# A change to a kernel

A Trainium2 kernel in raw Bass. Each change is traced through the code before it is run; then its result is given, and at the end why.

## The inputs

From the reference program:

~~~python
D_MODEL = 1024
BATCH = 1
SEQ = 512
DEPTH = 2
GRID_W = 64
CTX_LEN = 256
N_EVEN = (DEPTH + 1) // 2
N_ODD = DEPTH // 2
RMS_EPS = 1e-6
POOL_WIDTH = D_MODEL // 2
POOL_WINDOWS = (2, 4, 8, 16)
POOL_GROUP = POOL_WIDTH // len(POOL_WINDOWS)
HG_WIDTH = D_MODEL // 2
HG_HEAD_DIM = 128
HG_HEADS = HG_WIDTH // HG_HEAD_DIM
HG_CHUNK = 64
AB_IN = POOL_WIDTH + 5 * HG_WIDTH
AB_MIX = POOL_WIDTH + HG_WIDTH
ATT_HEAD_DIM = 128
ATT_HEADS = D_MODEL // ATT_HEAD_DIM
ATT_KV_HEADS = 2
ATT_GROUP = ATT_HEADS // ATT_KV_HEADS
ATT_IN = (ATT_HEADS + 2 * ATT_KV_HEADS) * ATT_HEAD_DIM
Q_BLOCK = 128
ROPE_THETA = 10000.0
FFN_HIDDEN = ((8 * D_MODEL + 3 * 256 - 1) // (3 * 256)) * 256
F32 = jnp.float32
N_A_LAYERS = DEPTH // 2
N_B_LAYERS = DEPTH - N_A_LAYERS
GATED_NORM_EPS = 1e-5
SSM_EXPAND = 2
SSM_D_INNER = SSM_EXPAND * D_MODEL
SSM_HEAD_DIM = 64
SSM_N_HEADS = SSM_D_INNER // SSM_HEAD_DIM
SSM_N_GROUPS = 8
SSM_D_STATE = 128
SSM_CONV = 4
SSM_CHUNK = 128
FFN_DIM = 2816
def setup_inputs(seed=0):
    out = dict(first_inputs(seed))
    for name, value in second_inputs(seed + 1).items():
        if name != "x":
            out[name + "_2"] = value
    return out
def setup_inputs(seed=0):
    import zlib
    import numpy as np
    out = dict(_drawn_inputs(seed))
    spreads = {}
    factors = {'norm_g': 2.796,
     'hg_lower': 8.0,
     'hg_onorm_g': 8.0,
     'att_qnorm_g': 8.0,
     'att_knorm_g': 8.0,
     'a_norm_2': 4.427,
     'ssm_conv_b_2': 4.906,
     'ssm_d_2': 200.0,
     'ssm_norm_2': 6.759,
     'kv_norm_2': 8.0,
     'b_norm_2': 8.0,
     'ffn_norm_2': 6.104}
    for name, (base, spread) in spreads.items():
        noise = np.random.default_rng([zlib.crc32(name.encode()), seed]).standard_normal(out[name].shape)
        drawn = base * np.exp(spread * noise) if base else spread * noise
        out[name] = __import__('jax').numpy.asarray(drawn.astype(out[name].dtype))
    for name, factor in factors.items():
        out[name] = (out[name] * factor).astype(out[name].dtype)
    return out
~~~

## The kernel

This version passes the check below. Parts that the changes do not touch are left out, as marked.

~~~python
import numpy as np
import concourse.bass as bass
from concourse import mybir
from contextlib import ExitStack
P = 128
D = 1024
ND = D // P
TL, TC = 512, 256
TA = TL + TC
HID = 2816
NH = HID // P
EPS = 1e-6
GEPS = 1e-5
RAW, SPL = 4, 2
KC = 11
# ... lines 16 to 19 left out
LEVELS = (1, 2, 4, 8, 16, 32, 64)
DI = 2048
NG = 8
NSH = 32
SCALE = float(P) ** -0.5
# ... lines 25 to 32 left out
NVEC = _n
# ... lines 34 to 42 left out
def upto(taken, n, seed=0):
    return taken[0], taken[1] + n + seed
class Counts:
    def __init__(self, make):
        self.make, self.sems, self.at = make, {}, {}
    def take(self, name, n):
        if name not in self.sems:
            self.sems[name], self.at[name] = self.make(name), 0
        base = self.at[name]
        self.at[name] += n
        return self.sems[name], base
def build(nc, xT, ctxT, cvec, vecs, cst, ada0n, ada0, ada1, w_ab_in, w_ab_out, w_pool, w_f0u, w_f0d, w_att_in, w_att_out,
          w_f1u, w_f1d, w_ssm, w_dt, w_ssm_out, w_kv, w_q, w_o, w_f2u, w_f2d, w_f3u, w_f3d, out):
    f32, f32r = mybir.dt.float32, mybir.dt.float32r
    ALU, ACT, AX = mybir.AluOpType, mybir.ActivationFunctionType, mybir.AxisListType
    ctx = ExitStack()
    with ctx:
# ... lines 60 to 69 left out
        K = 1024
# ... lines 71 to 77 left out
        w_raw = [seq(f"w_raw{i}", [P, KC, P]) for i in range(RAW)]
# ... lines 79 to 81 left out
        vec = seq("vec", [P, NVEC])
        ones = seq("ones", [P, P])
        ident = seq("ident", [P, P])
# ... lines 85 to 87 left out
        epsv = seq("epsv", [P, 4])
        small = seq("small", [P, 64])
        rstd = seq("rstd", [P, TL])
        o_xc = o
        xc = seq("xc", [P, ND, TC])
        A0 = 0
        two = [ctx.enter_context(nc.psum_tensor(f"two{i}", [P, 1024], f32)) for i in range(4)]
        ps = [two[i // 2][:, 512 * (i % 2):512 * (i % 2) + 512] for i in range(8)]
# ... lines 96 to 101 left out
        def arena(name, shape, off, dt=f32):
            t = at(name, shape, A0 + off, dt)
            assert made[name][1] <= A0 + ARENA, name
            return t
# ... lines 106 to 113 left out
        c_hi = arena("c_hi", [P, ND, TC], 32 * K, f32r)
        c_lo = arena("c_lo", [P, ND, TC], 40 * K, f32r)
        cnt = Counts(lambda n: ctx.enter_context(nc.semaphore(n)))
        raw_ready = [cnt.take(f"raw_ready{i}", 0)[0] for i in range(RAW)]
        split_done = cnt.take("split_done", 0)[0]
        hi_done = cnt.take("hi_done", 0)[0]
# ... lines 120 to 127 left out
        def astep(ins):
            steps["act"] += 1
            ins.then_inc(act_step, 1)
            nc.scalar.wait_ge(act_step, steps["act"])
        def vstep(ins):
            steps["dve"] += 1
            ins.then_inc(dve_step, 1)
            nc.vector.wait_ge(dve_step, steps["dve"])
        sent = {}
        def sig(eng, ins, taken, n=1):
            sent[taken] = sent.get(taken, 0) + n
            ins.then_inc(taken[0], n)
            eng.wait_ge(*upto(taken, sent[taken]))
        progress = {"chunk": 0, "tile": 0, "phase_in": 0}
        phases = []
        class Phase:
            def __init__(self):
                phases.append(self)
            def sp(self, sp): pass
            def pool(self, pool): pass
# ... lines 148 to 156 left out
        third = (arena("third_hi", [P, 8, P], 132 * K, f32r), arena("third_lo", [P, 8, P], 136 * K, f32r))
        fourth = (arena("fourth_hi", [P, 8, P], 128 * K, f32r), arena("fourth_lo", [P, 8, P], 140 * K, f32r))
        fourth0 = (arena("fourth0_hi", [P, 8, P], 140 * K, f32r), arena("fourth0_lo", [P, 8, P], 90 * K, f32r))
        fifth = (arena("fifth_hi", [P, 8, P], 48 * K, f32r), arena("fifth_lo", [P, 8, P], 52 * K, f32r))
# ... lines 161 to 166 stand in the diff
            def dve(self, dve, i, q): pass
            def pe(self, pe, i, n): pass
            def pe_between(self, pe, i, n, part, k): pass
# ... lines 170 to 177 stand in the diff
                self.seam_peel = tuple(sorted({1, 2, *peel})) if self.quad else None
                self.side, self.gate_ctx, self.early, self.free_k = side or Side(), gate_ctx, early, free_k
                self.spl = 2 * SPL if hi_act else SPL
                self.w, self.tiles, self.parts, self.kt, self.rhs, self.t = w, tiles, parts, kt, rhs, t
                self.ctx_rhs, self.ctx_from = ctx_rhs, ctx_from
                self.evac_act, self.evac_dve, self.gate, self.gate_k, self.rows = evac_act, evac_dve, gate, gate_k, rows
                self.table, self.hi_act, self.gate_c = table, hi_act, gate_c or gate_k
                self.chunk0, self.tile0 = progress["chunk"], progress["tile"]
                progress["chunk"] += tiles * parts
# ... lines 187 to 200 left out
            def sp(self, sp):
                def turn(i, a):
                    for j in range(RAW):
# ... lines 204 to 210 stand in the diff
                self.loops(sp, turn, self.seam_peel)
            def pool(self, pool):
                def turn(i, a):
                    seam = self.quad and isinstance(i, int)
                    for at_, j in enumerate((*range(SPL, RAW), *range(SPL)) if seam and i == 0 else range(RAW)):
                        s = j % self.spl
                        c = self.chunk0 // RAW
# ... lines 218 to 223 stand in the diff
                            pool.wait_ge(chunk_done, self.chunk0 + SPL)
                        elif seam and i == 1 and j < SPL:
# ... lines 226 to 231 left out
                        if not self.hi_act or a == 0:
                            nc.gpsimd.tensor_scalar(hi[:, 0:self.kt], w_raw[j][:, 0:self.kt], 1.0, 1.0, ALU.mult, ALU.mult).then_inc(hi_done, 1)
                        pool.wait_ge(hi_done, self.chunk0 + RAW * i + at_ + 1)
                        if seam and n == SPL - 1 and self.own_after:
                            pool.wait_ge(*self.own_after)
                        if seam and n == RAW:
                            pool.wait_ge(*self.gate_k(self.kt - 1))
                        nc.gpsimd.tensor_tensor(lo[:, 0:self.kt], w_raw[j][:, 0:self.kt], hi[:, 0:self.kt].bitcast(f32), ALU.subtract).then_inc(split_done, 1)
# ... lines 240 to 247 left out
            def pe(self, pe):
# ... lines 249 to 252 left out
                def first_pair():
# ... lines 254 to 256 left out
                    for rhs, out_ in sides:
                        for k in range(self.kt):
                            hi, lo = rhs(k)
                            pe.wait_ge(*(self.gate_k if rhs is self.rhs else self.gate_c)(k))
                            for n in range(SPL):
                                nc.tensor.matmul(out_(n), w_hi[n][:, k], hi, start=k == 0, stop=False)
                                nc.tensor.matmul(out_(n), w_hi[n][:, k], lo, start=False, stop=False)
# ... lines 264 to 269 stand in the diff
                        hi, lo = self.rhs(k)
                        for n in tiles:
# ... lines 272 to 274 left out
                            last = nc.tensor.matmul(self.out(n), w_l[:, k], hi, start=False, stop=k == self.kt - 1)
# ... lines 276 to 283 left out
                def turn(i, a):
# ... lines 285 to 292 left out
                    for n in range(SPL if head else 0, self.per):
                        bank = self.bank(n)
                        pe.wait_ge(mm_free, self.tile0 + self.per * i + n + 1 + NBANK - self.per)
                        if isinstance(i, int) and i == 0 and n == 0 and self.first_after:
                            pe.wait_ge(mm_free, self.tile0 + 1 + NBANK - self.per + self.first_after)
                        both = self.ctx_rhs is not None and self.per * a + n >= self.ctx_from
                        first_tile = self.early is not None and not head and isinstance(i, int) and i == 0 and n == 0
                        for part in range(self.parts):
# ... lines 301 to 306 left out
                            for half, (rhs, dst) in enumerate(((self.rhs, ps[bank][:, 0:self.t]),) + (
# ... lines 308 to 310 left out
                                for k in range(self.kt):
                                    kk = part * self.kt + k
                                    hi, lo = rhs(kk)
                                    if first_tile:
                                        pe.wait_ge(*self.early.tile_ready(k))
# ... lines 316 to 362 left out
        class OutGemm(Phase):
# ... lines 364 to 374 left out
                self.chunk0, self.tile0 = progress["chunk"], progress["tile"]
# ... lines 376 to 390 left out
            def sp(self, sp):
                for c in range(ND * self.parts):
# ... lines 393 to 395 left out
                    src = self.w[self.parts * t + part:self.parts * t + part + 1].rearrange("o p k f -> (o p) k f")
# ... lines 397 to 494 left out
            def __init__(self, t=TL, acc=None, bufs=None, bank=6, name="sq", between=(), so_far=None):
                self.n, self.bank, self.between, self.so_far = t, bank, between, so_far
                self.acc, self.bufs = wk[0] if acc is None else acc, wk[2:4] if bufs is None else bufs
                self.sq_ready, self.sq_added, self.sq_summed = cnt.take(f"{name}_ready", ND), cnt.take(f"{name}_added", ND - 2), cnt.take(f"{name}_summed", 1)
                self.done = upto(self.sq_summed, 1)
# ... lines 500 to 523 left out
            def __init__(self):
                self.sum = SquareSum()
                self.rstd_ready = cnt.take("rstd_ready", 1)
                self.done = upto(self.rstd_ready, 1)
# ... lines 528 to 545 left out
            def __init__(self, gain, acc=None, bufs=None):
                self.sum = SquareSum(acc=acc, bufs=bufs, between=(1, 2))
                self.rstd_ready = cnt.take("rstd_ready", 1)
                self.done = upto(self.rstd_ready, 1)
                self.gain, self.added, self.scaled = gain, cnt.take("x_added", ND), cnt.take("x_scaled", ND)
                self.hi, self.product = cnt.take("h_hi_ready", ND), None
# ... lines 552 to 582 left out
        x_sum2 = arena("x_sum2", [P, TL], 144 * K)
        class SeamTail:
# ... lines 585 to 633 left out
            def dve(self, g, dve, t):
# ... lines 635 to 641 left out
                if 0 < t <= end:
                    dve.wait_ge(*upto(self.crossed, t + 1))
                    ins = nc.vector.tensor_tensor(self.cross_acc[:] if t == end else self.cross_so_far, self.cross_so_far, dst, ALU.add)
# ... lines 645 to 742 left out
        rstd_c = arena("rstd_c", [P, TC], 128 * K)
        class BothSeamTail(SeamTail):
            def __init__(self, gain, next_gain, shift):
                super().__init__(gain, next_gain, shift)
                self.csum = SquareSum(TC, csq[2], csq, 7, "csq")
                self.c_rstd = cnt.take("c_rstd", 1)
# ... lines 749 to 778 left out
            def __init__(self, dst, t, r=None):
                self.dst, self.t, self.sum = dst, t, SquareSum(t)
                self.r = (rstd if r is None else r)[:, 0:t]
                self.rstd_ready = cnt.take("rstd_ready", 1)
                self.done = upto(self.rstd_ready, 1)
# ... lines 784 to 799 left out
        class Rms(Phase):
# ... lines 801 to 808 left out
            def act(self, act):
# ... lines 810 to 816 left out
                act.wait_ge(s, b + self.nt)
                astep(nc.scalar.activation(self.dst[:, 0:self.t], ps[6][:, 0:self.t], ACT.Ln, scale=1.0 / self.count,
                                           bias=epsv[:, self.eps:self.eps + 1]))
                sig(nc.scalar, nc.scalar.activation(self.dst[:, 0:self.t], self.dst[:, 0:self.t], ACT.Exp, scale=-0.5), self.rstd_ready)
            def pe(self, pe):
                for k in range(self.nt):
                    pe.wait_ge(self.sq_ready[0], self.sq_ready[1] + k + 1)
# ... lines 824 to 831 stand in the diff
                self.scaled, self.hi_ready, self.lo_ready = cnt.take("scaled", nt), cnt.take("h_hi_ready", nt), cnt.take("h_lo_ready", nt)
                self.done = (self.lo_ready[0], self.lo_ready[1] + nt)
            def tile_ready(self, k):
                return (self.lo_ready[0], self.lo_ready[1] + k + 1)
            def dve(self, dve):
                dve.wait_ge(*self.rms.done)
                if self.gate:
                    dve.wait_ge(*self.gate)
                for k in range(self.nt + 1):
# ... lines 841 to 843 left out
                    if k >= 1:
                        q = k - 1
                        dve.wait_ge(self.hi_ready[0], self.hi_ready[1] + q + 1)
                        src, hi = self.bufs[q % 2][:, 0:self.t], self.hi(q).bitcast(f32)
                        if self.shift:
                            ins = nc.vector.scalar_tensor_tensor(self.lo(q), src, self.shift(q), hi, ALU.add, ALU.subtract)
                        else:
                            ins = nc.vector.tensor_tensor(self.lo(q), src, hi, ALU.subtract)
                        sig(nc.vector, ins, self.lo_ready)
            def act(self, act):
                for k in range(self.nt):
# ... lines 855 to 860 stand in the diff
                self.x, self.y, self.nt, self.t, self.gain, self.rms, self.gate = xt, yt, nt, t, gain, rms, gate
                self.scaled, self.added = cnt.take("y_scaled", nt), cnt.take("x_added", nt)
            def ready(self, k):
                return (self.added[0], self.added[1] + k + 1)
            def dve(self, dve):
                dve.wait_ge(*(self.rms.done if self.rms else self.gate))
# ... lines 867 to 881 left out
            def __init__(self, name, off):
                self.raw = [arena(f"{name}_raw{i}", [P, D], off + 4 * K * i) for i in range(2)]
                self.c = arena(f"{name}_c", [P, 2, D], off + 8 * K)
                self.junk = [arena(f"{name}_junk{i}", [P, D], off + (16 + 4 * i) * K) for i in range(2)]
        class AdaC(Phase):
            def __init__(self, bufs, gate):
                super().__init__()
                self.bufs, self.gate = bufs, gate
                self.c_in, self.c_ready = cnt.take("c_in", 32), cnt.take("c_ready", 1)
            def sp(self, sp):
                if self.gate:
                    sp.wait_ge(*self.gate)
                for v in range(2):
                    sp.dma_start(self.bufs.c[:, v], cvec[v:v + 1, :].to_broadcast([P, D])).then_inc(self.c_in[0], 16)
# ... lines 896 to 898 left out
            def dve(self, dve):
                dve.wait_ge(*upto(self.c_ready, 1))
        class AdaRows:
            def __init__(self, w, layer, bufs):
                self.w, self.layer, self.bufs, self.m0, self.col = w, layer, bufs, 32 * layer, 16 - 16 * layer
# ... lines 904 to 906 left out
            def chunk(self, dve, n, pairs, j):
                dve.wait_ge(ada_in[j], 16 * (pairs + 1))
                for v in range(2):
                    dve.wait_ge(ada_used, 4 + 2 * (self.m0 + n) + v - 1)
                    nc.vector.scalar_tensor_tensor(self.bufs.junk[v][:], self.bufs.raw[j][:], 1.0, self.bufs.c[:, v], ALU.mult, ALU.mult,
                                                   accum_out=mods[self.layer][:, v, bass.ds(self.col + n, 1)]).then_inc(ada_used, 1)
        class AdaTurns:
            def __init__(self, rows, first, per, until):
                self.rows, self.first, self.per, self.until = rows, first, per, until
# ... lines 916 to 928 left out
            def __init__(self, w, tail):
                self.w, self.tail = w, tail
                self.row_in = [cnt.take(f"row_in{i}", 16 * 12) for i in range(4)]
                self.used = cnt.take("row_used", 96)
                self.c_in, self.c_ready = cnt.take("row_c_in", 32), cnt.take("row_c_ready", 1)
                self.scaled, self.added = cnt.take("y_scaled", ND), cnt.take("x_added", ND)
                self.done = upto(self.used, 96)
# ... lines 936 to 989 left out
            def __init__(self, gain, shift):
                self.gain, self.shift = gain, shift
                self.sq, self.sum, self.c_rstd = cnt.take("c_sq", 1), cnt.take("c_sum", 1), cnt.take("c_rstd", 1)
                self.scaled, self.hi, self.lo = cnt.take("c_norm", ND), cnt.take("c_hi_ready", ND), cnt.take("c_lo_ready", ND)
                self.done = upto(self.lo, ND)
# ... lines 995 to 1022 left out
        class LatChainSide(Side):
# ... lines 1024 to 1074 left out
            def pe(self, pe, i, n):
                if (i, n) == (7, 1):
                    pe.wait_ge(*upto(self.folded, ND))
                    nc.tensor.matmul(ps[6][:], ones[:], self.acc, start=True, stop=True).then_inc(self.sum[0], 1)
        class CtxChainSide(Side):
            def __init__(self, add_gain, tail, gain, shift):
                self.add_gain, self.tail, self.gain, self.shift = add_gain, tail, gain, shift
                self.scaled, self.added = cnt.take("y_scaled", ND), cnt.take("x_added", ND)
                self.sq, self.sum, self.c_rstd = cnt.take("c_sq", 1), cnt.take("c_sum", 1), cnt.take("c_rstd", 1)
                self.norm, self.hi, self.lo = cnt.take("c_norm", ND), cnt.take("c_hi_ready", ND), cnt.take("c_lo_ready", ND)
                self.done = upto(self.lo, ND)
# ... lines 1086 to 1102 left out
            def act(self, act, i, n):
                if (i, n) == (0, 1):
                    act.wait_ge(*upto(self.added, ND))
                    nc.scalar.activation(ch_sq[:, :, :], xc[:, :, :], ACT.Square, scale=1.0 / 32).then_inc(self.sq[0], 1)
                    nc.scalar.preload_act_table_set(LN_EXP)
                if (i, n) == (0, 3):
                    act.wait_ge(*upto(self.sum, 1))
                    astep(nc.scalar.activation(rstd_c[:], ps[6][:, 0:TC], ACT.Ln, bias=epsv[:, 0:1]))
                    nc.scalar.activation(rstd_c[:], rstd_c[:], ACT.Exp, scale=-0.5).then_inc(self.c_rstd[0], 1)
                if (i, n) in ((1, 0), (1, 1)):
                    for k in range(4 * n, 4 * n + 4):
                        act.wait_ge(*upto(self.norm, k + 1))
                        nc.scalar.activation(c_hi[:, k], wk[k % 2][:, 0:TC], ACT.Identity, bias=self.shift(k)).then_inc(self.hi[0], 1)
            def pe(self, pe, i, n):
                if (i, n) == (0, 2):
                    pe.wait_ge(*upto(self.sq, 1))
                    for k in range(ND):
# ... lines 1120 to 1190 stand in the diff
                    last = nc.vector.tensor_tensor(sums[:, v], ps[4][:, 0:32].rearrange("p (n v) -> p v n", v=2)[:, v], V("ada_b", 0, 16), ALU.add)
                vstep(last)
                for v in range(2):
# ... lines 1194 to 1200 stand in the diff
                self.layer, self.a, self.b, self.gates, self.gate = layer, a, b, gates, gate
                self.ready = cnt.take("mods_ready", 1)
                self.done = upto(self.ready, 1)
# ... lines 1204 to 1221 left out
        def z_evac_act(g, act, i, a):
# ... lines 1223 to 1227 left out
            for n in range(4):
# ... lines 1229 to 1234 left out
                if a >= 2 and n >= 2:
# ... lines 1236 to 1239 left out
                    nc.scalar.activation(f, f, ACT.Identity, scale=omlv[:, d:d + 1], bias=lbv[:, d:d + 1]).then_inc(f_ready[0], 1)
# ... lines 1241 to 1245 left out
            def __init__(self):
                super().__init__()
                self.val = loaded(2)
                self.diff, self.lb = cnt.take("lb_diff", 1), cnt.take("lb_ready", 1)
# ... lines 1250 to 1261 left out
        class Windows:
            def __init__(self, edges):
                self.edges = edges
                self.ready = cnt.take("pool_y", 4)
            def dve(self, g, dve, turn):
# ... lines 1267 to 1272 left out
                for w in (2 * turn, 2 * turn + 1):
# ... lines 1274 to 1276 left out
                    src = 2
                    for j in range(w + 1):
# ... lines 1279 to 1281 left out
                        src = dst
# ... lines 1283 to 1299 left out
        t_end = lambda b, d: small[:, 32 + 12 * b + 6 * d:38 + 12 * b + 6 * d]
        t_ends = lambda b: small[:, 32 + 12 * b:44 + 12 * b].rearrange("p (d c) -> p d c", d=2)
        mix_hi = [arena(f"mix_hi{k}", [P, TA], (48 + 3 * (k if k < 4 else 8 + 4 * (k - 4))) * K, f32r) for k in range(8)]
        mix_lo = [arena(f"mix_lo{k}", [P, TA], (48 + 3 * (4 + k if k < 3 else 10 if k == 3 else 9 + 4 * (k - 4))) * K, f32r) for k in range(8)]
        TAIL_POOL = {2: (0,), 3: (1,), 4: (2, 3)}
# ... lines 1305 to 1310 stand in the diff
            def pe_between(self, pe, i, n, part, k):
                at_ = ((1, 0, 6), (1, 1, 5), (2, 0, 2), (2, 0, 6), (2, 1, 4), (3, 0, 1), (3, 0, 6))
                if isinstance(i, int) and i == 5 and (n, part, k) in at_:
                    hg.level(pe, 0, at_.index((n, part, k)))
        class Hgrn(Phase):
# ... lines 1316 to 1429 left out
            def pe(self, pe):
                open_slot = lambda *use: self.open_slot(pe, *use)
                level = lambda h, l: self.level(pe, h, l)
                def turned(dst, src, n):
# ... lines 1434 to 1469 left out
                def tail_sum(t):
                    open_slot("sum", t)
                    dst, sq = self.slot("sum", t), z[:, 10 + 4 * t]
# ... lines 1473 to 1523 left out
            def joined(self, act, h, l):
# ... lines 1525 to 1531 left out
                if l:
                    act.wait_ge(*upto(self.k_stepped, 7 * h + l))
                    src, scale, bias = both(hg_kk[h % 2][:, 0], LEVELS[l], TA), 1.0, 0.0
                else:
                    src, scale, bias = both(z[:, 9 + 4 * h], 1, TA), -1.0, ones[:, 0:1]
# ... lines 1537 to 1541 left out
            def block(self, act, h, l):
                half, src = LEVELS[l], self.chunks("level", h, l)
# ... lines 1544 to 1563 left out
            def act(self, act):
# ... lines 1565 to 1570 left out
                for h in range(HEADS + 1):
# ... lines 1572 to 1600 left out
                    sq = z[:, 10 + 4 * t]
# ... lines 1602 to 1744 left out
            def __init__(self, t, hi_buf, lo_buf):
                self.t, self.hi_buf, self.lo_buf = t, hi_buf, lo_buf
                self.silu, self.gated, self.hi = cnt.take("silu_ready", NH), cnt.take("swiglu_gated", NH), cnt.take("hid_hi_ready", NH)
# ... lines 1748 to 1776 left out
        class HeadSide(Side):
            def __init__(self, heads, chain, tables_free):
                self.heads, self.chain, self.val, self.tables_free = heads, chain, loaded(2), tables_free
                n = len(heads)
                self.head_sq, self.head_sum, self.head_rstd = cnt.take("head_sq", n), cnt.take("head_sum", n), cnt.take("head_rstd", n)
                self.product = None
                self.last_q = max(m for m, (_, t, _) in enumerate(heads) if t == TL)
            def sums(self, m):
# ... lines 1785 to 1893 left out
            def __init__(self, gate):
                super().__init__()
                self.gate, self.val = gate, loaded(2)
# ... lines 1897 to 1902 left out
            def __init__(self, dst, tiles, classes, val, total, tail):
                self.classes = classes
                self.dst, self.tiles, self.val = dst, tiles, val
                self.scaled, self.tail = cnt.take("scaled", total), tail
                self.swapped, self.turned, self.roped = cnt.take("rope_swapped", tiles), cnt.take("rope_parts", 2 * tiles), cnt.take("roped", tiles)
# ... lines 1908 to 1937 left out
            def __init__(self, gain):
                self.gain, self.free = gain, cnt.take("h_free", ND - 1)
                self.scaled, self.hi, self.lo = cnt.take("x_scaled", ND), cnt.take("h_hi_ready", ND), cnt.take("h_lo_ready", ND)
# ... lines 1941 to 1985 left out
            def __init__(self, pairs):
                self.groups = [pairs[i:i + 4] for i in range(0, len(pairs), 4)]
                n = len(self.groups)
                self.turned, self.copied = cnt.take("turned", n), cnt.take("turned_copied", n)
                self.done, self.attention = upto(self.copied, n), None
# ... lines 1991 to 2092 left out
                        nc.vector.tensor_tensor(self.heads[h]["lo"], ps[6 + h % 2][:], self.heads[h]["hi"].bitcast(f32), ALU.subtract).then_inc(self.lo[0], 1)
# ... lines 2094 to 2308 left out
            def __init__(self, tail):
                self.tail, self.scaled = tail, cnt.take("scaled", 32)
                self.first, self.tap, self.out = cnt.take("conv_first", 32), cnt.take("conv_tap", 2 * 32), cnt.take("conv_out", 32)
# ... lines 2312 to 2367 left out
        class DtSide(Side):
# ... lines 2369 to 2434 left out
            def dve(self, dve, i, n):
# ... lines 2436 to 2438 left out
                bias = vec[0:NSH, a:a + 1]
# ... lines 2440 to 2482 left out
        class Ssd(Phase):
# ... lines 2484 to 2486 left out
                self.w_z, self.chunk0, self.tile0 = product.w, progress["chunk"], progress["tile"]
# ... lines 2488 to 2502 left out
            def sp(self, sp):
                for m in range(2 * NG):
                    n = self.chunk0 + m
                    sp.wait_ge(split_done, n + 1)
                    src = self.w_z[32 + m:33 + m].rearrange("o p k f -> (o p) k f")
# ... lines 2508 to 2667 left out
            def act(self, act):
# ... lines 2669 to 2705 left out
                def rounded(g):
                    for t in range(2):
                        act.wait_ge(*upto(self.scaled, 2 * g + t + 1))
                        nc.scalar.copy(ssm_hi[2 * g + t][:], s_out[t][:]).then_inc(self.hi[0], 1)
# ... lines 2710 to 2737 left out
            def dve(self, dve):
# ... lines 2739 to 2800 left out
                for g in range(NG):
# ... lines 2802 to 2822 left out
                    for k in range(4):
                        if k == 2 and g + 1 < NG:
                            gates(g)
                        for t in range(2):
# ... lines 2827 to 2829 left out
                            if k == 0:
                                dve.wait_ge(*upto(self.e_ready, 2 * g + t + 1))
                                dve.wait_ge(*upto(self.yo, 2 * g + t + 1))
                                ins = nc.vector.tensor_tensor(e, e, ps[6][:], ALU.mult)
                            elif k == 1:
                                dve.wait_ge(*upto(self.yd, 4 * g + 2 * t + 2))
                                ins = nc.vector.tensor_tensor(e, e, ps[4 + t][:], ALU.add)
                            elif k == 2:
                                ins = nc.vector.scalar_tensor_tensor(e, x_, vec[:, a + 2 * g + t:a + 2 * g + t + 1], e, ALU.mult, ALU.add)
                            else:
                                dve.wait_ge(*upto(self.z_gated, 2 * g + t + 1))
                                ins = nc.vector.tensor_tensor(x_, e, z_gate[(2 * g + t) % 4][:], ALU.mult)
# ... lines 2842 to 2846 left out
            def __init__(self, layer, tail):
                self.layer, self.tail, self.scaled = layer, tail, cnt.take("scaled", 2 * NH)
                self.first, self.tap = cnt.take("conv_first", 2 * NH), cnt.take("conv_tap", 4 * NH)
                self.silu, self.gated, self.hi = cnt.take("silu_ready", NH), cnt.take("swiglu_gated", NH), cnt.take("hid_hi_ready", NH)
# ... lines 2851 to 2888 left out
        class Load(Phase):
            def __init__(self):
                super().__init__()
            def sp(self, sp):
                sp.dma_start(vec[:], vecs).then_inc(const_in, 16)
                a, w = CST["ident"]
                sp.dma_start(ident[:], cst[:, a:a + w]).then_inc(const_in, 16)
            def dve(self, dve):
# ... lines 2897 to 2899 left out
                for sem_, n in SEEDS:
                    if n and sem_ is not mm_free and sem_ is not chunk_done and sem_ is not split_done:
# ... lines 2902 to 2907 left out
            def pool(self, pool):
                pool.sem_inc(split_done, RAW)
# ... lines 2910 to 2913 left out
        class Store(Phase):
            def __init__(self, rms):
                super().__init__()
                self.rms, self.scaled = rms, cnt.take("out_scaled", ND)
            def dve(self, dve):
                dve.wait_ge(*self.rms.done)
# ... lines 2920 to 2927 left out
        xt, xct = lambda k: x[:, k], lambda k: xc[:, k]
        yt, yct = lambda k: y[:, k], lambda k: yc[:, k]
        hhi, hlo = lambda k: h_hi[:, k], lambda k: h_lo[:, k]
        hrhs = lambda k: (h_hi[:, k], h_lo[:, k])
        crhs = lambda k: (c_hi[:, k], c_lo[:, k])
        hcrhs = lambda k: (h_hi[:, k, 0:TC], h_lo[:, k, 0:TC])
        always = lambda k: (const_in, 32)
        gain = lambda v, q, l=0: lambda k: gains[l][:, v, q, k:k + 1]
        shift = lambda v, q, l=0: lambda k: mods[l][:, v, 24 * q + k:24 * q + k + 1]
# ... lines 2937 to 2945 stand in the diff
        hp = HgPrep()
        wins = Windows(hp.val)
        turns0 = AdaTurns(rows0, 0, 8, 4)
        def first_mixer_dve(g, dve, i, a):
# ... lines 2950 to 2952 left out
                wins.dve(g, dve, a - 4)
# ... lines 2954 to 2960 stand in the diff
        gm = OutGemm(w_ab_out, 1, 8, lambda k: (mix_hi[k][:, LAT], mix_lo[k][:, LAT]), tail, ctx_rhs=lambda k: (mix_hi[k][:, CTX], mix_lo[k][:, CTX]),
                     k_gate=lambda k: upto(hg.pool_lo, 4) if k < 4 else upto(hg.mix_lo, k - 3), banks=(0, 1, 4), ctx_banks=(2, 3, 5), led=2, third=third, third_free=upto(hg.o_ready, HEADS - 1))
# ... lines 2963 to 2966 left out
        def ffn_add(up, down, ap, evac, tail, early=None, first_after=0):
            g = Gemm(up, 2 * NH, 1, 8, hrhs, evac_act=evac.act, evac_dve=evac.dve, gate_k=ap and ap.tile_ready, table=ACT.Silu, early=early,
                     own=(third, fourth, fifth) if ap else (), own_after=ap and ap.total_begun, first_after=first_after)
# ... lines 2970 to 2973 left out
        gu = Gemm(w_f0u, 2 * NH, 1, 8, hrhs, evac_act=sw.act, evac_dve=sw.dve, gate_k=tail.tile_ready, table=ACT.Silu, side=rows1, peel=tuple(range(1, 11)),
                  own=(third, fourth0, fifth), own_after=tail.total_begun)
# ... lines 2976 to 3022 left out
        def conv_ffn(layer, up, down, before, r, first_after=0):
# ... lines 3024 to 3099 left out
def kernel(**inp):
# ... lines 3101 to 3103 left out
    def chunks(w, kt, order=None):
# ... lines 3105 to 3109 left out
    def cols(v):
# ... lines 3111 to 3164 left out
~~~

## The check

Each version is built for the chip and then run in the instruction-level simulator with its race detector on. The run must end, and the outputs must be finite and agree with the reference within bounds. A version can fail by a data race, a semaphore race, a deadlock, NaN or inf, wrong values, a read of memory that it has not written, or a refusal by the build. The simulator fills memory that was never written with NaN and refuses most reads of bytes that still belong to an earlier tile.

## Change 1, to the kernel above

~~~diff
--- before.py
+++ after.py
@@ -161,6 +161,8 @@
         LAG = 2
         class Side:
             def sp(self, sp, i, j): pass
+            def pool(self, pool): pass
+            def pe_first(self, pe, k): pass
             def act_first(self, act): pass
             def dve_first(self, dve): pass
             def act(self, act, i, q): pass
@@ -170,8 +172,9 @@
         class Gemm(Phase):
             def __init__(self, w, tiles, parts, kt, rhs, t=TL, ctx_rhs=None, ctx_from=0, evac_act=None, evac_dve=None,
                          peel=(), gate=None, gate_k=None, gate_c=None, rows=None, table=None, hi_act=False, side=None, gate_ctx=None,
-                         early=None, free_k=None, third=None, first_after=0, own=(), own_after=None, ctx_pairs=False):
+                         early=None, free_k=None, third=None, first_after=0, own=(), own_after=None, ctx_pairs=False, preloaded=0):
                 super().__init__()
+                self.preloaded = preloaded
                 self.ctx_pairs = ctx_pairs
                 self.own, self.own_after = own, own_after
                 self.third, self.first_after, self.quad = third, first_after, len(own) == RAW - SPL + 1
@@ -204,7 +207,8 @@
                         late = self.quad and isinstance(i, int) and i == 1 and j < SPL
                         sp.wait_ge(split_done, self.chunk0 + RAW * i + j + (1 + RAW - SPL if late else 1))
                         src = self.w[bass.ds(RAW * i + j, 1)].rearrange("o p k f -> (o p) k f")
-                        sp.dma_start(w_raw[j][:, 0:self.kt], src).then_inc(raw_ready[j], 16)
+                        if not (isinstance(i, int) and RAW * i + j < self.preloaded):
+                            sp.dma_start(w_raw[j][:, 0:self.kt], src).then_inc(raw_ready[j], 16)
                         if self.rows:
                             self.rows.sp(sp, i, a, j)
                         self.side.sp(sp, i, j)
@@ -218,6 +222,8 @@
                         pool.wait_ge(raw_ready[j], 16 * (c + i + 1))
                         n = RAW * i + j
                         hi, lo = self.split(i, j)
+                        if isinstance(i, int) and n == SPL:
+                            self.side.pool(pool)
                         if seam and i == 0 and j >= SPL:
                             pool.wait_ge(chunk_done, self.chunk0)
                         elif self.third and isinstance(i, int) and n == SPL:
@@ -264,6 +270,8 @@
                                 last = nc.tensor.matmul(out_(n), w_lo[n][:, k], hi, start=False, stop=k == self.kt - 1)
                                 if k == self.kt - 1 and rhs is sides[-1][0]:
                                     last.then_inc(chunk_done, 1)
+                            if rhs is self.rhs:
+                                self.side.pe_first(pe, k)
                 def first_quad():
                     pe.wait_ge(split_done, RAW + self.chunk0 + RAW)
                     def pair(k, tiles):
@@ -824,8 +832,9 @@
                     nc.tensor.matmul(ps[6][:, 0:self.t], ones[:], self.bufs[k % 2][:, 0:self.t], start=k == 0,
                                      stop=k == self.nt - 1).then_inc(self.sq_summed[0], 1)
         class Apply(Phase):
-            def __init__(self, src, nt, t, gain, shift, hi, lo, rms, gate=None, by=None, bufs=None):
+            def __init__(self, src, nt, t, gain, shift, hi, lo, rms, gate=None, by=None, bufs=None, inside=None):
                 super().__init__()
+                self.inside = inside or {}
                 self.by, self.bufs = rstd if by is None else by, bufs or wk
                 self.src, self.nt, self.t, self.gain, self.shift, self.hi, self.lo = src, nt, t, gain, shift, hi, lo
                 self.rms, self.gate = rms, gate
@@ -855,6 +864,8 @@
                     act.wait_ge(self.scaled[0], self.scaled[1] + k + 1)
                     bias = self.shift(k) if self.shift else 0.0
                     sig(nc.scalar, nc.scalar.activation(self.hi(k), self.bufs[k % 2][:, 0:self.t], ACT.Identity, bias=bias), self.hi_ready)
+                    if k in self.inside:
+                        self.inside[k](act)
         class Residual(Phase):
             def __init__(self, xt, yt, nt, t, gain, rms, gate=None):
                 super().__init__()
@@ -1120,71 +1131,115 @@
                         last = nc.tensor.matmul(ps[6][:, 0:TC], ones[:], ch_sq[:, k], start=k == 0, stop=k == ND - 1)
                     last.then_inc(self.sum[0], 1)
         ada_n = [arena(f"ada_n{k}", [P, 2 * D], (48 + 8 * k if k < 6 else 64 + 8 * k) * K) for k in range(ND)]
-        ada_row = arena("ada_row", [2, 2 * D], 32 * K)
+        ada_lo = [arena(f"ada_lo{k}", [P, 2 * D], (48 + 8 * k if k < 6 else 64 + 8 * k) * K, f32r) for k in range(ND)]
+        ada_hi = [arena(f"ada_hi{i}", [P, 512], (24 + 2 * i if i < 4 else 132 + 2 * i) * K, f32r) for i in range(6)]
+        ada_row = arena("ada_row", [4, 2 * D], 32 * K)
         x_sq = arena("x_sq", [P, ND, TL], 0)
-        xc_sq = arena("xc_sq", [P, ND, TC], 16 * K)
+        xc_sq = arena("xc_sq", [P, ND, TC], 48 * K)
         c_silu = arena("c_silu", [P, ND, 2], 40 * K)
-        x_sum = arena("x_sum", [P, TL], 42 * K)
-        xc_sum = arena("xc_sum", [P, TC], 44 * K)
+        c_four = arena("c_four", [P, ND, 4], 40 * K + 256, f32r)
+        row_pair = small[0:4, 0:2]
         class Start(Phase):
-            def __init__(self):
+            def __init__(self, w):
                 super().__init__()
+                self.w = w
                 self.w_in = [cnt.take(f"row_in{k}", 16) for k in range(ND)]
                 self.x_in, self.xc_in = cnt.take("x_in", 16), cnt.take("xc_in", 16)
-                self.c_ready, self.sq, self.sums = cnt.take("st_c", 1), cnt.take("st_sq", 2), cnt.take("st_sums", 2)
-                self.folded = cnt.take("st_folded", 2)
-                self.in_ps, self.copied, self.turned = cnt.take("st_rows", 4), cnt.take("st_copied", 4), cnt.take("st_turned", 1)
+                self.c_hi, self.c_ready, self.sq, self.xc_squared = cnt.take("c_ready", 1), cnt.take("st_c", 2), cnt.take("st_sq", 2), cnt.take("c_sq", 1)
+                self.hi, self.lo, self.used = cnt.take("hg_mix_hi", 4 * ND), cnt.take("hg_mix_lo", 4 * ND), cnt.take("row_used", 4 * ND)
+                self.folded, self.c_folded = cnt.take("st_folded", 1), cnt.take("lc_folded", 3)
+                self.summed, self.c_summed = cnt.take("st_sums", 1), cnt.take("c_sum", 1)
+                self.copied, self.dve_copied, self.turned = cnt.take("st_copied", 2), cnt.take("turned_copied", 2), cnt.take("st_turned", 1)
                 self.mods, self.rstd, self.rstd_c = cnt.take("st_mods", 1), cnt.take("rstd_ready", 1), cnt.take("c_rstd", 1)
                 self.done = upto(self.rstd, 1)
             def sp(self, sp):
+                def chunk(j):
+                    sp.dma_start(w_raw[j][:, 0:8], self.w[j:j + 1].rearrange("o p k f -> (o p) k f")).then_inc(raw_ready[j], 16)
                 for k in range(ND):
-                    if k == 2:
+                    if k == 3:
                         sp.dma_start(x[:, :, :], xT.rearrange("(k p) t -> p k t", p=P)).then_inc(self.x_in[0], 16)
-                    if k == 4:
-                        sp.dma_start(xc[:, :, :], ctxT.rearrange("(k p) t -> p k t", p=P)).then_inc(self.xc_in[0], 16)
+                    if k == ND - 1:
+                        chunk(0)
                     sp.dma_start(ada_n[k][:], ada0n[k:k + 1].rearrange("o p f -> (o p) f")).then_inc(self.w_in[k][0], 16)
+                chunk(1)
+                sp.dma_start(xc[:, :, :], ctxT.rearrange("(k p) t -> p k t", p=P)).then_inc(self.xc_in[0], 16)
             def pe(self, pe):
-                pe.wait_ge(*upto(self.c_ready, 1))
+                pe.wait_ge(*upto(self.c_ready, 2))
+                def turn(q):
+                    pe.wait_ge(*(upto(self.copied, q + 1) if q < 2 else upto(self.dve_copied, q - 1)))
+                    for n in range(4 * q, 4 * q + 4):
+                        last = nc.tensor.matmul(ps[4][:, 2 * n:2 * n + 2], ada_row[:, n * P:(n + 1) * P], row_pair, start=n == 0, stop=True, skip_group_check=True)
+                    return last
                 for k in range(ND):
-                    pe.wait_ge(*upto(self.w_in[k], 16))
                     for q in range(4):
-                        last = nc.tensor.matmul(ps[q][0:2, :], c_silu[:, k], ada_n[k][:, 512 * q:512 * q + 512], start=k == 0, stop=k == ND - 1)
-                        if k == ND - 1:
-                            last.then_inc(self.in_ps[0], 1)
-                    if k == 4:
+                        p, cols = 4 * k + q, slice(512 * q, 512 * q + 512)
+                        pe.wait_ge(*upto(self.hi, p + 1))
+                        nc.tensor.matmul(ps[q][0:4, :], c_four[:, k], ada_hi[p % 6][:], start=k == 0, stop=False)
+                        pe.wait_ge(*upto(self.lo, p + 1))
+                        nc.tensor.matmul(ps[q][0:4, :], c_four[:, k], ada_lo[k][:, cols], start=False, stop=k == ND - 1).then_inc(self.used[0], 1)
+                    if k == 5:
                         pe.wait_ge(*upto(self.folded, 1))
-                        nc.tensor.matmul(ps[6][:], ones[:], x_sum[:], start=True, stop=True).then_inc(self.sums[0], 1)
-                    if k == 6:
-                        pe.wait_ge(*upto(self.folded, 2))
-                        nc.tensor.matmul(ps[7][:, 0:TC], ones[:], xc_sum[:], start=True, stop=True).then_inc(self.sums[0], 1)
+                        nc.tensor.matmul(ps[6][:], ones[:], x_sq[:, 0], start=True, stop=True).then_inc(self.summed[0], 1)
                 for q in range(4):
-                    pe.wait_ge(*upto(self.copied, q + 1))
-                    for n in range(4 * q, 4 * q + 4):
-                        last = nc.tensor.transpose(ps[4][:, 2 * n:2 * n + 2], ada_row[:, n * P:(n + 1) * P], ident[0:2, 0:2])
+                    last = turn(q)
                 last.then_inc(self.turned[0], 1)
+            def ctx_sum(self, pe):
+                pe.wait_ge(*upto(self.c_folded, 3))
+                nc.tensor.matmul(ps[7][:, 0:TC], ones[:], xc_sq[:, 0], start=True, stop=True).then_inc(self.c_summed[0], 1)
+            def pool_fold(self, pool):
+                pool.wait_ge(*upto(self.xc_squared, 1))
+                for i, n in enumerate((4, 2, 1)):
+                    nc.gpsimd.tensor_tensor(xc_sq[:, 0:n], xc_sq[:, 0:n], xc_sq[:, n:2 * n], ALU.add).then_inc(self.c_folded[0], 1)
+                    pool.wait_ge(*upto(self.c_folded, i + 1))
+            def ctx_rstd(self, act):
+                act.wait_ge(*upto(self.c_summed, 1))
+                astep(nc.scalar.activation(ps[7][:, 0:TC], ps[7][:, 0:TC], ACT.Ln, bias=epsv[:, 0:1]))
+                nc.scalar.activation(ps[7][:, 0:TC], ps[7][:, 0:TC], ACT.Exp, scale=-0.5).then_inc(self.rstd_c[0], 1)
             def act(self, act):
                 a, w = VEC["c"]
-                nc.scalar.activation(c_silu[:, :, :].rearrange("p k v -> p (k v)"), vec[:, a:a + w], ACT.Silu).then_inc(self.c_ready[0], 1)
+                astep(nc.scalar.activation(c_silu[:, :, :].rearrange("p k v -> p (k v)"), vec[:, a:a + w], ACT.Silu))
+                nc.scalar.copy(c_four[:, :, 0:2], c_silu[:, :, :]).then_inc(self.c_hi[0], 1)
                 nc.scalar.preload_act_table_set(LN_EXP)
-                act.wait_ge(*upto(self.x_in, 16))
-                nc.scalar.activation(x_sq[:, :, :], x[:, :, :], ACT.Square, scale=1.0 / 32).then_inc(self.sq[0], 1)
+                def rounded(k):
+                    act.wait_ge(*upto(self.w_in[k], 16))
+                    for q in range(4):
+                        p = 4 * k + q
+                        if p >= 6:
+                            act.wait_ge(*upto(self.used, p - 5))
+                        nc.scalar.copy(ada_hi[p % 6][:], ada_n[k][:, 512 * q:512 * q + 512]).then_inc(self.hi[0], 1)
+                for k in range(ND):
+                    rounded(k)
+                    if k == 2:
+                        act.wait_ge(*upto(self.x_in, 16))
+                        for i in range(2):
+                            nc.scalar.activation(x_sq[:, 4 * i:4 * i + 4], x[:, 4 * i:4 * i + 4], ACT.Square, scale=1.0 / 32).then_inc(self.sq[0], 1)
+                    if k == 5:
+                        act.wait_ge(*upto(self.summed, 1))
+                        nc.scalar.copy(x_sum2[:], ps[6][:])
+                        astep(nc.scalar.activation(ps[6][:], ps[6][:], ACT.Ln, bias=epsv[:, 0:1]))
+                        nc.scalar.activation(ps[6][:], ps[6][:], ACT.Exp, scale=-0.5).then_inc(self.rstd[0], 1)
+                for q in range(2):
+                    act.wait_ge(*upto(self.used, 4 * ND - 3 + q))
+                    nc.scalar.copy(ada_row[:, 512 * q:512 * q + 512], ps[q][0:4, :]).then_inc(self.copied[0], 1)
                 act.wait_ge(*upto(self.xc_in, 16))
-                nc.scalar.activation(xc_sq[:, :, :], xc[:, :, :], ACT.Square, scale=1.0 / 32).then_inc(self.sq[0], 1)
-                act.wait_ge(*upto(self.sums, 1))
-                astep(nc.scalar.copy(x_sum2[:], ps[6][:]))
-                astep(nc.scalar.activation(ps[6][:], ps[6][:], ACT.Ln, bias=epsv[:, 0:1]))
-                sig(nc.scalar, nc.scalar.activation(ps[6][:], ps[6][:], ACT.Exp, scale=-0.5), self.rstd)
-                act.wait_ge(*upto(self.sums, 2))
-                astep(nc.scalar.activation(ps[7][:, 0:TC], ps[7][:, 0:TC], ACT.Ln, bias=epsv[:, 0:1]))
-                sig(nc.scalar, nc.scalar.activation(ps[7][:, 0:TC], ps[7][:, 0:TC], ACT.Exp, scale=-0.5), self.rstd_c)
-                for q in range(4):
-                    act.wait_ge(*upto(self.in_ps, q + 1))
-                    nc.scalar.copy(ada_row[:, 512 * q:512 * q + 512], ps[q][0:2, :]).then_inc(self.copied[0], 1)
+                nc.scalar.activation(xc_sq[:, :, :], xc[:, :, :], ACT.Square, scale=1.0 / 32).then_inc(self.xc_squared[0], 1)
             def dve(self, dve):
-                dve.wait_ge(*upto(self.sq, 1))
-                nc.vector.tensor_reduce(x_sum[:], x_sq[:, :, :].rearrange("p k t -> p t k"), AX.X, ALU.add).then_inc(self.folded[0], 1)
-                dve.wait_ge(*upto(self.sq, 2))
-                nc.vector.tensor_reduce(xc_sum[:], xc_sq[:, :, :].rearrange("p k t -> p t k"), AX.X, ALU.add).then_inc(self.folded[0], 1)
+                nc.vector.tensor_tensor(row_pair, ident[0:4, 0:2], ident[0:4, 2:4], ALU.add).then_inc(self.c_ready[0], 1)
+                dve.wait_ge(*upto(self.c_hi, 1))
+                nc.vector.tensor_tensor(c_four[:, :, 2:4], c_silu[:, :, :], c_four[:, :, 0:2].bitcast(f32), ALU.subtract).then_inc(self.c_ready[0], 1)
+                for k in range(ND):
+                    for q in range(4):
+                        p, cols = 4 * k + q, slice(512 * q, 512 * q + 512)
+                        dve.wait_ge(*upto(self.hi, p + 1))
+                        nc.vector.tensor_tensor(ada_lo[k][:, cols], ada_n[k][:, cols], ada_hi[p % 6][:].bitcast(f32), ALU.subtract).then_inc(self.lo[0], 1)
+                    if k == 3:
+                        dve.wait_ge(*upto(self.sq, 2))
+                        vstep(nc.vector.tensor_tensor(x_sq[:, 0:4], x_sq[:, 0:4], x_sq[:, 4:8], ALU.add))
+                        vstep(nc.vector.tensor_tensor(x_sq[:, 0:2], x_sq[:, 0:2], x_sq[:, 2:4], ALU.add))
+                        nc.vector.tensor_tensor(x_sq[:, 0], x_sq[:, 0], x_sq[:, 1], ALU.add).then_inc(self.folded[0], 1)
+                for q in range(2, 4):
+                    dve.wait_ge(*upto(self.used, 4 * ND - 3 + q))
+                    nc.vector.tensor_copy(ada_row[:, 512 * q:512 * q + 512], ps[q][0:4, :]).then_inc(self.dve_copied[0], 1)
                 dve.wait_ge(*upto(self.turned, 1))
                 sums = ps[5][:, 0:32].rearrange("p (v n) -> p v n", v=2)
                 for v in range(2):
@@ -1194,7 +1249,6 @@
                     nc.vector.scalar_tensor_tensor(gains[0][:, v, 0], sums[:, v, 8:16], 1.0, V("norm_g", 0, 8), ALU.add, ALU.mult)
                     last = nc.vector.tensor_copy(mods[0][:, v, 0:16], sums[:, v])
                 sig(nc.vector, last, self.mods)
-                dve.wait_ge(*upto(self.rstd_c, 1))
         class AdaEnd(Phase):
             def __init__(self, layer, a, b, gates, gate):
                 super().__init__()
@@ -1305,6 +1359,13 @@
         def both(v, half, n):
             return bass.AP(v.tensor, v.offset, [list(v.ap[0]), [2 * half, n // (2 * half)], [TA + half, 2], [1, half]])
         class FirstHead(Side):
+            def __init__(self, start):
+                self.start = start
+            def pool(self, pool):
+                self.start.pool_fold(pool)
+            def pe_first(self, pe, k):
+                if k == 4:
+                    self.start.ctx_sum(pe)
             def pe(self, pe, i, n):
                 if isinstance(i, int) and (i, n) == (5, 0):
                     hg.diagonal(pe, 0)
@@ -2937,9 +2998,9 @@
         vgain = lambda name, i=0: lambda k: V(name, i + k)
         same = lambda g: lambda k: g
         Load()
-        st = Start()
-        ap = Apply(xt, ND, TL, gain(0, 0), shift(0, 0), hhi, hlo, st, by=ps[6], bufs=ps[2:4])
-        apc = Apply(xct, ND, TC, gain(1, 0), shift(1, 0), lambda k: c_hi[:, k], lambda k: c_lo[:, k], st, by=ps[7], bufs=ps[2:4])
+        st = Start(w_ab_in)
+        ap = Apply(xt, ND, TL, gain(0, 0), shift(0, 0), hhi, hlo, st, by=ps[6], bufs=ps[2:4], inside={5: st.ctx_rstd})
+        apc = Apply(xct, ND, TC, gain(1, 0), shift(1, 0), lambda k: c_hi[:, k], lambda k: c_lo[:, k], st, by=ps[7], bufs=ps[2:4], gate=upto(st.rstd_c, 1))
         ada_bufs0 = AdaBufs("ada0", 96 * K)
         rows0 = AdaRows(ada0, 0, ada_bufs0)
         AdaC(ada_bufs0, None)
@@ -2954,7 +3015,7 @@
             if a == 4:
                 hg.queries(dve, 0)
         gm = Gemm(w_ab_in, 24, 1, 8, hrhs, ctx_rhs=crhs, evac_act=z_evac_act, peel=(1, 2, 3, 4, 5), gate_k=ap.tile_ready, gate_c=apc.tile_ready, rows=turns0, third=third,
-                  evac_dve=first_mixer_dve, side=FirstHead(), ctx_pairs=True)
+                  evac_dve=first_mixer_dve, side=FirstHead(st), ctx_pairs=True, preloaded=2)
         AdaEnd(0, 16, 48, (1, 2, 3), (ada_used, 4 + 2 * 32))
         hg = Hgrn(gm.all_read, wins)
         tail = BothSeamTail(gain(0, 1), gain(0, 2), shift(0, 1))
~~~

### Trace

1. Hunks in order.
   - `Side` gains `pool` and `pe_first`.
   - `Gemm` gains `preloaded`. Its SP skips the DMA when `RAW * i + j < self.preloaded`, its Pool calls `side.pool` at n == SPL, and `first_pair` calls `side.pe_first(pe, k)`.
   - `Apply` gains `inside`, called on ACT after hi(k).
   - `Start` is rewritten: hi/lo f32r splits `ada_hi` (six slots) and `ada_lo` (over `ada_n`), a four-column stationary `c_four`, a matmul with `row_pair` in place of the transposes, folds by adds, and a context square sum deferred into the Gemm. Several semaphore names are shared.
   - `xc_sq` moves to 48 K, and `x_sum` and `xc_sum` go. DVE's closing wait on `rstd_c` goes, and `apc` gets `gate=upto(st.rstd_c, 1)`.

2. Space. `ada_n` k=0..5 fills 48–96 K, k=6 112–120 K, k=7 120–128 K. `ada_hi` 0..3 fills 24–32 K, and slots 4 and 5 fill 140–144 K. `x_sum2` starts at 144 K, and `third` is 132–140 K. `x_sq` fills 0–16 K, `ada_row` 32–40 K. `c_silu` takes 64 bytes at 40 K, and `c_four` 128 bytes from 40 K + 256. `AdaC` loads c at 104–112 K and row buffers lie at 96–104 K, between the `ada_n` tiles. These ranges are disjoint, apart from the deliberate `ada_lo` and `xc_sq` aliases.

3. Is `ada_lo` over `ada_n` safe? ACT reads quarter q into `ada_hi[p % 6]` and raises `hi`. DVE waits `hi` ≥ p+1, then subtracts in place: source and destination are the same fp32 bytes, element for element. The Trainium skill on VectorE gives `tensor_tensor` no 2-port mode, so no second half is written ahead of its read. PE waits `lo` ≥ p+1.

4. Slot reuse in `ada_hi`: p=6 waits `used` ≥ 1, meaning p=0's second matmul has completed. That matmul waited for `lo` 1, so DVE's read of slot 0 is over too. p=31 waits `used` ≥ 26, the count p=25 raises (slot 1, and 31 % 6 = 1).

5. Accumulation: for k=0 each q opens its own bank ps[q] with `start`. Fifteen more matmuls add to it, and k=7's low part stops it. Rows 0–1 use rounded c and rows 2–3 its remainder, so row v plus row v+2 is wanted. `row_pair` = ident[0:4,0:2] + ident[0:4,2:4] has rows (1,0),(0,1),(1,0),(0,1), and the fp32 matmul over four partitions gives that sum.

6. ps[4]: only n=0 has `start=True`. It clears the whole bank's bits, so later disjoint column pairs find clear bits and overwrite, one of the two idioms the Trainium skill's PSUM text permits. ps[4] has no other group in `Start`.

7. Counts for evacuation: q=0 needs `used` 29, q=1 30, q=2 31, q=3 32, exactly each bank's last matmul. `turn` waits `copied` 1, 2 and `dve_copied` 1, 2. Four copies, four waits, none short.

8. `c_four`: ACT's `astep` completes `c_silu` before the rounding copy, which raises `c_hi`. DVE waits for it, and PE waits count 2, which also covers `row_pair`. Does DVE's first read of `ident` follow its load? `Load`'s DVE opening lines are left out, so this is undecided and no finding rests on it.

9. Latent sum: ACT squares after k=2 in two parts. DVE waits `sq` 2 after k=3 and folds 8→4→2→1 with `vstep` between dependent adds. PE sums `x_sq[:, 0]` after k=5, and ACT waits `summed` after rounding k=5. PE reaching that point needs `hi` 24, which `rounded(5)` has already issued. No cycle arises.

10. ACT copies ps[6] to `x_sum2` without `astep`, then Ln overwrites ps[6]. This is a write after a read on one engine, where Ln itself reads the same ps[6] that it overwrites, and the dependent Exp after Ln still has `astep`. The copy's output is not read there. Nothing stale is read.

11. `xc_sq` at 48 K overwrites `ada_lo[0]`. ACT writes it after `used` ≥ 30, beyond all four k=0 matmuls and their DVE reads. Pool folds after `xc_squared` with a semaphore wait after each add. PE waits `c_folded` 3. Another early writer of 48–56 K would be a mixer buffer, and `mix_hi[0]` belongs to later mixing; the address of `z` is left out.

12. Deferred loop: `apc` DVE waits `rstd_c`, ACT raises it in `ap` at k=5 after `c_summed`, PE raises that in `first_pair` at k=4, and PE needs Pool's fold. PE at k=4 needs lo(4), which DVE makes in trip 5 from hi(4), already issued by ACT. Latent tiles 0–4 therefore do not depend on the blocked ACT call. If the latent side runs first in `sides`, the context side comes after; that list is left out.

13. Pool reaches the fold only after `raw_ready[2]`. SP issues that DMA after rows.sp for j=0 and j=1. There are two row buffers and 32 rows over four turns. If j=1 asked for rows 2 and 3, SP could wait on DVE row work that follows `apc` in program order, which would close a cycle. `chunk` shows `ada_used` starting from 4. The SP bodies of `AdaTurns` and `AdaRows` are left out, so the placement of those waits is not on the page; this stays a risk, not an established hang.

14. Preload: SP loads w[0] and w[1] into `w_raw[0]` and `w_raw[1]`, each raising `raw_ready[j]` by 16. The Gemm skips exactly n=0 and n=1 at i=0, and Pool waits 16·(0+0+1) as before. Layout and slice [:, 0:8] match kt=8. n=2 and n=3 still load normally.

15. Shared names: `Counts.take` returns a fresh base, so `AdaC`'s `c_ready` starts at 1 after `Start`'s, and `row_used` at 32. Visible later waits go through `upto`. The removed `rstd_c` wait is replaced by the gate in `Apply.dve`. ps[6] and ps[7] are separate banks, so PE's context sum does not meet DVE's reads of ps[6].

16. Weighing: no printed line produces a race, a bad value or an unwritten read. The riskiest new access is the folded `xc_sq`, closed by `pe.wait_ge(*upto(self.c_folded, 3))`; the riskiest dependence is Pool's wait for chunk 2 behind the row loads, whose lines are missing. The forecast is a pass, with a deadlock as the chief alternative.

Verdict before the run: it passes the check (chance of passing: 62 in 100).

### Result

The version passed the check. It also gave the right result on a Trainium2 chip.

## Why change 1 passed

A near version failed with a data race:

~~~text
RaceCondition: Single-core race (core 0)
READ(xc_sq_147) without proper synchronization with prior op WRITE(third_hi_87) which is Pool instruction #13, but this READ is only synchronized with Pool instructions through #12.
Prior Instruction I-1391 :  PL TensorScalarPtr out=[dt.float32r@third_hi_87_set:[[1024, 128], [1, 1024]]] in=[dt.float32@w_raw2_51_set:[[1408, 128], [1, 1024]], 1, 1] op0=AluOpType.mult reverse0=False op1=AluOpType.mult reverse1=False apply_transpose=False is_tensor_scalar_addr=False is_scalar_tensor_tensor=False is_tensor_tensor_scan=False negate_second_output=False  update:S[hi_done]++1
[cut]
~~~

From that version to this one:

~~~diff
--- before.py
+++ after.py
@@ -1136,5 +1136,5 @@
         ada_row = arena("ada_row", [4, 2 * D], 32 * K)
         x_sq = arena("x_sq", [P, ND, TL], 0)
-        xc_sq = arena("xc_sq", [P, ND, TC], 132 * K)
+        xc_sq = arena("xc_sq", [P, ND, TC], 48 * K)
         c_silu = arena("c_silu", [P, ND, 2], 40 * K)
         c_four = arena("c_four", [P, ND, 4], 40 * K + 256, f32r)
~~~

The easiest place to break is the life of `xc_sq` inside the Gemm. In `turn`, Pool runs `self.side.pool(pool)` (the three folds) and then, behind `pool.wait_ge(chunk_done, self.chunk0 + SPL)`, which did not hold it back in the near version, the split of chunk 2, whose `tensor_scalar` writes `third_hi` at 132 K. PE reads the folded `xc_sq[:, 0]` in `ctx_sum`, after only `pe.wait_ge(*upto(self.c_folded, 3))`. That wait covers the folds, not Pool's next write.

The line that keeps it right is `xc_sq = arena("xc_sq", [P, ND, TC], 48 * K)`. The 8 KiB buffer fills 48–56 K, clear of `third` at 132–140 K, and its former owner `ada_lo[0]` is finished: ACT has waited for `used` 30 before squaring.

The near version put it at 132 K, over both third tiles. Its message names a read of `xc_sq_147` synchronized through Pool #12, against #13, the split of `w_raw2` into `third_hi_87`. The reader is cut off; it is likely the PE matmul, with #12 the last fold.

The rule comes from the code and the message: a wait on a producer's count orders nothing that the producer issues afterwards.

The trace in hindsight. The forecast was right. Step 11 decided most: `xc_sq` moves over a finished `ada_lo[0]`, with `used` ≥ 30 correctly counted. Step 2 placed `third` at 132–140 K, but no step followed Pool's split of chunk 2 right after the fold.

Step 16 is right that the wait puts the read after the folds, but it gives only half of what makes the read safe: "closed by `pe.wait_ge(*upto(self.c_folded, 3))`". The near diff leaves that wait in place, and that version raced; the address 48 K keeps Pool's next write off these bytes.

Steps 8, 11, 12 and 13 rested on left-out lines (the load of `ident`, the address of `z`, the order in `sides`, the row waits). The pass settles these doubts for the simulator, and the correct chip run shows no hang from step 13's suspected cycle there.

To carry over. When a side task is inserted before an engine's regular work and another engine reads its result later, check that the result's bytes avoid everything the first engine writes next without waiting for that reader. A wait on the side task's count does not hold that later write back.
